# A change to a kernel

A Trainium2 kernel in raw Bass. Each change is traced through the code before it is run; then its result is given, and at the end why.

## The inputs

From the reference program:

~~~python
D_MODEL = 1024
BATCH = 1
SEQ = 256
DEPTH = 2
HEAD_DIM = 128
A_GROUPS = 4
A_GROUP_DIM = 128
A_WIDTH = A_GROUPS * A_GROUP_DIM
CHUNK = 128
NSA_HEADS = 8
NSA_KV_GROUPS = 2
NSA_WIDTH = NSA_HEADS * HEAD_DIM
NSA_KV_WIDTH = 3 * 2 * NSA_KV_GROUPS * HEAD_DIM
CMP_BLOCK = 32
CMP_STRIDE = 16
SLC_BLOCK = 64
N_SELECT = 16
WINDOW = 512
Q_BLOCK = 32
MEM_TOKENS = 256
MEM_HEADS = 4
MEM_WIDTH = MEM_HEADS * HEAD_DIM
ROPE_DIM = HEAD_DIM // 4
ROPE_THETA = 500000.0
EPS = 1e-6
NEG_INF = -1e30
FORCED_SCORE = 1e4
IN_SIZES = (A_WIDTH, A_WIDTH, A_WIDTH,
            NSA_WIDTH, NSA_WIDTH, NSA_HEADS * 3, NSA_KV_WIDTH,
            MEM_WIDTH, MEM_WIDTH,
            3 * D_MODEL)
D_IN = sum(IN_SIZES)
kernel_name = "hybrid_gmlp_nsa_memory_block"
_drawn_inputs = setup_inputs
def setup_inputs(seed: int = 0) -> dict:
    key = jax.random.key(seed)
    ks = jax.random.split(key, 24)
    f32 = jnp.float32
    def nrm(k, shape, scale):
        return jax.random.normal(k, shape, f32) * scale
    x = nrm(ks[0], (BATCH, SEQ, D_MODEL), 1.0)
    mem = nrm(ks[1], (BATCH, MEM_TOKENS, D_MODEL), 1.0)
    offsets = jax.random.randint(ks[2], (BATCH, 1), 0, 4096, dtype=jnp.int32)
    positions = offsets + jnp.arange(SEQ, dtype=jnp.int32)[None, :]
    return {
        "x": x,
        "mem": mem,
        "positions": positions,
        "norm_gain": 1.0 + nrm(ks[3], (DEPTH, D_MODEL), 0.05),
        "w_in": nrm(ks[4], (DEPTH, D_MODEL, D_IN), D_MODEL ** -0.5),
        "ln_v_gain": 1.0 + nrm(ks[5], (DEPTH, A_WIDTH), 0.05),
        "ln_v_bias": nrm(ks[6], (DEPTH, A_WIDTH), 0.02),
        "w_spatial": nrm(ks[7], (DEPTH, A_GROUPS, CHUNK, CHUNK), 0.5 * CHUNK ** -0.5),
        "b_spatial": 1.0 + nrm(ks[8], (DEPTH, A_GROUPS, CHUNK), 0.1),
        "cmp_pe_k": nrm(ks[9], (DEPTH, CMP_BLOCK, HEAD_DIM), 0.1),
        "cmp_w1_k": nrm(ks[10], (DEPTH, CMP_BLOCK, HEAD_DIM, HEAD_DIM), (CMP_BLOCK * HEAD_DIM) ** -0.5),
        "cmp_w2_k": nrm(ks[11], (DEPTH, HEAD_DIM, HEAD_DIM), HEAD_DIM ** -0.5),
        "cmp_pe_v": nrm(ks[12], (DEPTH, CMP_BLOCK, HEAD_DIM), 0.1),
        "cmp_w1_v": nrm(ks[13], (DEPTH, CMP_BLOCK, HEAD_DIM, HEAD_DIM), (CMP_BLOCK * HEAD_DIM) ** -0.5),
        "cmp_w2_v": nrm(ks[14], (DEPTH, HEAD_DIM, HEAD_DIM), HEAD_DIM ** -0.5),
        "mem_norm_gain": 1.0 + nrm(ks[15], (D_MODEL,), 0.05),
        "w_mem_kv": nrm(ks[16], (DEPTH, D_MODEL, 2 * MEM_WIDTH), D_MODEL ** -0.5),
        "w_branch_a": nrm(ks[17], (DEPTH, A_WIDTH, D_MODEL), A_WIDTH ** -0.5),
        "w_branch_b": nrm(ks[18], (DEPTH, NSA_WIDTH, D_MODEL), NSA_WIDTH ** -0.5),
        "w_branch_c": nrm(ks[19], (DEPTH, MEM_WIDTH, D_MODEL), MEM_WIDTH ** -0.5),
        "w_out": nrm(ks[20], (DEPTH, D_MODEL, D_MODEL), D_MODEL ** -0.5),
        "final_norm_gain": 1.0 + nrm(ks[21], (D_MODEL,), 0.05),
    }
def setup_inputs(seed=0):
    import zlib
    import numpy as np
    out = dict(_drawn_inputs(seed))
    spreads = {}
    factors = {'ln_v_gain': 7.064,
     'ln_v_bias': 28.478,
     'cmp_pe_k': 56.375,
     'cmp_pe_v': 4.681,
     'mem_norm_gain': 8.0,
     'cmp_w1_k': 2.865,
     'cmp_w2_k': 2.817}
    for name, (base, spread) in spreads.items():
        noise = np.random.default_rng([zlib.crc32(name.encode()), seed]).standard_normal(out[name].shape)
        drawn = base * np.exp(spread * noise) if base else spread * noise
        out[name] = __import__('jax').numpy.asarray(drawn.astype(out[name].dtype))
    for name, factor in factors.items():
        out[name] = (out[name] * factor).astype(out[name].dtype)
    return out
~~~

## The kernel

This version passes the check below. Parts that the changes do not touch are left out, as marked.

~~~python
from contextlib import ExitStack
import numpy as np
import concourse.bass as bass
from concourse import mybir
F32 = mybir.dt.float32
F32R = mybir.dt.float32r
I32 = mybir.dt.int32
ACT = mybir.ActivationFunctionType
ALU = mybir.AluOpType
AX = mybir.AxisListType
P = 128
D = 1024
S = 256
M = 256
DEPTH = 2
KT = D // P
HD = 128
# ... lines 18 to 23 left out
CB, CS = 32, 16
NCMP = 16
HALF = 16
ROT = 32
EPS = 1e-6
# ... lines 29 to 37 left out
CW = 1024
RAW = 4
SPL = 4
LEAD = 3
BLOCKS = (["MK0", "MK1", "MV0", "MV1", "KC", "VC", "KS", "KW", "VS", "VW", "AV0", "AV1", "AU0", "AU1", "AZ0", "AZ1",
           "WK0", "WK1", "WV0", "WV1", "Q0", "Q1", "Q2", "Q3", "CQ0", "CQ1", "CZ0", "CZ1", "BZ0", "BZ1", "BZ2", "BZ3"]
          + [f"MG{i}" for i in range(12)] + [f"BR{i}" for i in range(8)] + [f"OUT{i}" for i in range(4)])
AT = {name: i for i, name in enumerate(BLOCKS)}
NB = len(BLOCKS)
NC = 2 * NB
KIND = ["".join(c for c in name if c.isalpha()) for name in BLOCKS]
# ... lines 49 to 52 left out
UNITS = ([("mem", h) for h in range(MH)]
# ... lines 54 to 57 left out
PV_OF = {}
for _u, (_k, _h) in enumerate(UNITS):
# ... lines 60 to 65 stand in the diff
CMP_DIAG = {AT["WV0"]: 0, AT["Q0"]: 1}
CMP_TANH = {AT["WV0"]: 0, AT["Q0"]: 1}
CMP_OUT = {AT["WV1"]: 0, AT["Q1"]: 1}
OA_HI = {AT["WV0"]: 0, AT["WV1"]: 1}
N_COPY, N_ROPE, N_GATED = (count_before(k, NB) for k in (COPIED, ROPED, GATED))
# ... lines 71 to 76 left out
def trunk(nc, x, mem, positions, stream, par, rows, mem_gain, final_gain, rot_consts, out):
    ctx = ExitStack()
    with ctx:
        def sb(name, shape, dt=F32):
            return ctx.enter_context(nc.sbuf_tensor(name, shape, dt))
        def sem(name):
            return ctx.enter_context(nc.semaphore(name))
# ... lines 84 to 90 left out
        xs = sb("xs", [P, 2, D])
        h_hi = sb("h_hi", [P, KT, S], F32R)
        h_lo = sb("h_lo", [P, KT, S], F32R)
        o_hi = sb("o_hi", [P, 16, S], F32R)
        o_lo = sb("o_lo", [P, 16, S], F32R)
        gates = sb("gates", [P, 24, S])
        xn = gates[:, 0:8, :].rearrange("p a b -> p (a b)").rearrange("p (t d) -> p t d", t=2)
        mems = gates[:, 8:16, :].rearrange("p a b -> p (a b)").rearrange("p (t d) -> p t d", t=2)
# ... lines 99 to 124 left out
        pos = zt[0:ROT, 0:S].bitcast(I32)
        rc = sb("rc", [ROT, 2])
        pars = sb("pars", [P, NPAR])
        lnb = sb("lnb", [P, 3, AW])
        mgain = sb("mgain", [P, KT])
# ... lines 130 to 136 left out
        neg = sb("neg", [P, 2, NCMP + 2 * P], F32R)
        keep = sb("keep", [P, 2, NCMP])
# ... lines 139 to 144 stand in the diff
        stats = sb("stats", [P, 2, 6])
        mvar = sb("mvar", [P, 2, 2])
# ... lines 147 to 150 left out
        tc = bank("tc")
        pv = bank("pv")
# ... lines 153 to 165 stand in the diff
        tanh_m = sem("tanh_m")
        wg_split_hi, wg_split_lo = sem("wg_split_hi"), sem("wg_split_lo")
        g_mm, g_tanh, g_half, g_tr, g_ready = map(sem, ("g_mm", "g_tanh", "g_half", "g_tr", "g_ready"))
        v_stats, lstd_step, vn_scaled, vn_gained, vn_ready = map(
            sem, ("v_stats", "lstd_step", "vn_scaled", "vn_gained", "vn_ready"))
        ua_ready, mixed_a, oa_sum, oa_prod, oa_hi, oa_lo = map(
            sem, ("ua_ready", "mixed_a", "oa_sum", "oa_prod", "oa_hi", "oa_lo"))
        blk_ready, blk_hi, blk_lo = sem("blk_ready"), sem("blk_hi"), sem("blk_lo")
        diag_ready, cmp_sum, cmp_tanh, cmp_act, cmp_mm, cmp_ready = map(
            sem, ("diag_ready", "cmp_sum", "cmp_tanh", "cmp_act", "cmp_mm", "cmp_ready"))
        scores, maxed, expd, wstep, weighted = sem("scores"), sem("maxed"), sem("expd"), sem("wstep"), sem("weighted")
        turned, pt_ready, pv_done, o_prod, ob_hi, ob_lo = map(
            sem, ("turned", "pt_ready", "pv_done", "o_prod", "ob_hi", "ob_lo"))
        mix_prod, mix_add, mix_hi, mix_lo = sem("mix_prod"), sem("mix_add"), sem("mix_hi"), sem("mix_lo")
        x_added, fin = sem("x_added"), sem("fin")
        def after(eng, s, n):
# ... lines 182 to 188 stand in the diff
            return l * N_ROPE + count_before(ROPED, AT[name]) + 1
        def n_gated(l, name):
            return l * N_GATED + count_before(GATED, AT[name]) + 1
        def wait_evacuated(eng, l, b):
            p = b - 2
            while p >= 0 and KIND[p] in ("WK", "WV"):
# ... lines 195 to 200 left out
            if k in COPIED:
                eng.wait_ge(copied, n_copied(l, name))
# ... lines 203 to 238 left out
        def rope_view(b):
# ... lines 240 to 246 left out
            t = copy_target(b)[0:ROT]
            r = rot.rearrange("p (a n) -> p a n", a=2)
            return t, r, *[y[:, :].unsqueeze(1).to_broadcast([ROT, 2, S]) for y in (cosb, sinb)]
        block = ctx.enter_context(nc.Block())
        @block.sync
        def _(sp):
            def chunk(c):
# ... lines 254 to 264 stand in the diff
                    if l == 1:
                        sp.wait_ge(memory_out, 32)
# ... lines 267 to 273 stand in the diff
                        sp.dma_start(pars[:, :], par[l]).then_inc(pars_in, 16)
                        sp.dma_start(lnb[:, :, :], rows[l:l + 1].to_broadcast([P, 3, AW])).then_inc(pars_in, 16)
                    chunk(l * NC + i)
                    if l == 0 and i == 3:
                        sp.wait_ge(h_lo_done, KT)
                        sp.wait_ge(h_hi_done, KT)
                        sp.dma_start(memory_hi, o_hi[:, 0:KT, :].rearrange("p k m -> p (k m)").bitcast(F32)).then_inc(memory_out, 16)
                        sp.dma_start(memory_lo, o_lo[:, 0:KT, :].rearrange("p k m -> p (k m)").bitcast(F32)).then_inc(memory_out, 16)
            sp.wait_ge(oa_sum, 2 * DEPTH)
            sp.dma_start(lnb[:, 0:2, :].rearrange("p a n -> p (a n)"),
                         final_gain.to_broadcast([P, D])).then_inc(pars_in, 16)
            for t in range(2):
                sp.wait_ge(fin, t + 1)
                sp.dma_start(out[t * P:(t + 1) * P, :], xn[:, t, :]).then_inc(out_done, 16)
            sp.wait_ge(memory_out, 32)
            sp.wait_ge(out_done, 32)
        @block.tensor
        def _(pe):
            def three(dst, a_hi, a_lo, b_hi, b_lo, first, last):
                pe.matmul(dst, a_hi, b_hi, start=first, stop=False, skip_group_check=True)
# ... lines 294 to 311 stand in the diff
                if half == 0 and k not in ("WK", "WV"):
                    wait_evacuated(pe, l, b)
                p = pj[b % 2]
                whi, wlo = w_hi[:, s, :], w_lo[:, s, :]
                if k in ("WK", "WV"):
# ... lines 317 to 320 left out
                    part = 2 * (b - AT[k + "0"]) + half
                    for i in range(2):
                        l4 = 2 * part + i
                        mm = three(acc, bh[:, P * l4:P * l4 + P], bl[:, P * l4:P * l4 + P],
                                   whi[:, 512 * i:512 * i + 512], wlo[:, 512 * i:512 * i + 512],
                                   l4 == 0, l4 == 7)
                elif k in TOKEN_MAJOR:
                    ah, al = (o_hi, o_lo) if k == "MV" else (h_hi, h_lo)
                    for t in range(2):
                        for j in range(4):
                            kt = 4 * half + j
                            mm = three(p[:, 256 * t:256 * t + 256], ah[:, kt, P * t:P * t + P],
# ... lines 333 to 335 left out
                else:
                    for j in range(KT):
                        if k == "BR":
                            kt = KT * half + j
                            ah, al = o_hi, o_lo
                            if kt < 4:
                                dst, first, last = p[:, 0:256], kt == 0, kt == 3
                            elif kt < 12:
                                dst, first, last = p[:, 256:512], kt == 4, kt == 11
                            else:
                                dst, first, last = sc[:, 512 * (b % 2):512 * (b % 2) + 256], kt == 12, kt == 15
                        else:
# ... lines 348 to 353 stand in the diff
            def branch_gates(l):
                pe.wait_ge(wg_split_lo, l + 1)
                for j in range(KT):
                    mm = three(tr[0:24, 0:S], wg_hi[:, 24 * j:24 * j + 24], wg_lo[:, 24 * j:24 * j + 24],
                               h_hi[:, j, :], h_lo[:, j, :], j == 0, j == KT - 1)
                mm.then_inc(g_mm, 1)
            def turn_gates(l):
                pe.wait_ge(g_half, l + 1)
                for t in range(2):
                    mm = pe.transpose(tc[:, 24 * t:24 * t + 24], gt[:, P * t:P * t + P], ident[0:24, 0:24])
                mm.then_inc(g_tr, 1)
            def spatial(l):
                pe.wait_ge(vn_ready, 2 * (l + 1))
                pe.wait_ge(wsm, l + 1)
                for t, dst in enumerate((mi, pv)):
                    for g in range(AG):
                        mm = pe.matmul(dst[:, P * g:P * g + P], vn[:, t, P * g:P * g + P],
                                       pars[:, PAR["ws"]][:, P * g:P * g + P], start=True, stop=True)
# ... lines 372 to 377 stand in the diff
            def compress_out(l, i):
# ... lines 379 to 381 left out
                else:
                    pe.wait_ge(cmp_ready, 2 * l + 1)
                    for g in range(GROUPS):
                        mm = pe.matmul(tc[0:NCMP, HD * g:HD * g + HD], hs[:, NCMP * g:NCMP * g + NCMP],
                                       pars[:, PAR["w2_v"]], start=True, stop=True)
                    mm.then_inc(cmp_mm, 1)
            def score(l, u):
                kind, h = UNITS[u]
                if u == 0:
# ... lines 391 to 396 stand in the diff
                                       start=True, stop=True)
                    mm.then_inc(scores, 1)
# ... lines 399 to 409 left out
                else:
                    for j in range(2):
                        pe.matmul(sc[:, 512 * j:512 * j + 272], q[:, h + j, 0:P], keys[:, g, 0:272],
                                  start=True, stop=False)
                        mm = pe.matmul(sc[:, 512 * j:512 * j + 272], identr[:, :], neg[:, 0, :],
                                       start=False, stop=True)
                    mm.then_inc(scores, 1)
            def turn(l, u):
# ... lines 418 to 420 left out
                if kind == "mem":
                    pm = probs_mem()
                    for kt in range(2):
                        for t in range(2):
                            mm = pe.transpose(tr[:, 256 * kt + P * t:256 * kt + P * t + P],
# ... lines 426 to 433 left out
                for j in range(n):
                    at = P * (h % REP + j)
                    mm = pe.transpose(tc[0:NCMP, at:at + P], probs[:, j, 0:NCMP], ident[:, :])
                mm.then_inc(turned, 1)
            def values(l, u):
# ... lines 439 to 444 left out
                if kind == "mem":
                    for kt in range(2):
                        mm = pe.matmul(pv[:, 0:256], mv[:, kt, P * h:P * h + P], pt[:, kt, 0:256],
                                       start=kt == 0, stop=kt == 1)
                    mm.then_inc(pv_done, 1)
# ... lines 450 to 453 left out
                for kt in tiles:
                    for br in range(2):
                        pe.matmul(pv[:, :], vals[:, kt, br, HD * g:HD * g + HD], pt[:, 2 * br + kt, :],
                                  start=first, stop=False)
                        first = False
                pe.matmul(pv[:, :], vcmp[:, HD * g:HD * g + HD], ptc[:, :], start=False, stop=True).then_inc(pv_done, 1)
# ... lines 460 to 475 stand in the diff
                        pe.wait_ge(blk_lo, 2 * l + 2)
                    if b == AT["BR0"]:
# ... lines 478 to 480 left out
                    if KIND[b] == "BR":
                        if b - AT["BR0"] >= 2:
                            pe.wait_ge(mix_prod, 8 * l + b - AT["BR0"] - 1)
# ... lines 484 to 489 stand in the diff
                        spatial(l)
# ... lines 491 to 513 left out
        def _(act):
            def split(c):
                if c >= DEPTH * NC:
                    return
                act.wait_ge(raw_in[c % RAW], 16 * (c // RAW + 1))
                if c >= SPL:
# ... lines 520 to 536 stand in the diff
                    wait_block(act, n - 2, AT["OUT3"])
                for k in range(KT):
                    act.wait_ge(h_tr, 4 * n + k // 2 + 1)
                    act.activation(hi[:, k, :], banks[k // 2][:, 256 * (k % 2):256 * (k % 2) + 256], ACT.Copy,
                                   scale=gain[:, k:k + 1]).then_inc(h_hi_done, 1)
            def first_half(l, b):
                k = KIND[b]
# ... lines 544 to 560 left out
            def exps(l, u):
# ... lines 562 to 564 left out
                if kind == "mem":
                    pm = probs_mem()
                    for t in range(2):
                        ins = act.activation(pm[:, t, :], sc[:, 256 * t:256 * t + 256], ACT.Exp,
                                             bias=negmax[:, 0, t:t + 1], accum_out=sums[:, 0, t:t + 1])
                elif kind == "late":
                    act.activation(probs[:, 0, 0:NCMP], sc[:, 0:NCMP], ACT.Exp, bias=negmax[:, 0, 0:1],
                                   accum_out=sums[:, 0, 0:1])
                    for br in range(2):
                        a = NCMP + P * br
                        ins = act.activation(probs[:, :, a:a + P], sc2[:, :, a:a + P], ACT.Exp,
                                             bias=negmax[:, 0, br + 1:br + 2], accum_out=sums[:, 0, br + 1:br + 2])
                else:
                    for j in range(2):
                        for i, (a, e) in enumerate(((0, NCMP), (NCMP, NCMP + P), (NCMP + P, NCMP + 2 * P))):
                            ins = act.activation(probs[:, j, a:e], sc[:, 512 * j + a:512 * j + e], ACT.Exp,
# ... lines 581 to 602 left out
            def out_hi(l, u):
                i = PV_OF[u]
                act.wait_ge(o_prod, l * NPV + i + 1)
                act.activation(out_place(o_hi, u), out_source(u), ACT.Copy).then_inc(ob_hi, 1)
# ... lines 607 to 620 stand in the diff
                    s = b - FIRST_SLOT
                    split(c + LEAD)
# ... lines 623 to 628 left out
                    if b == AT["MV0"]:
                        act.wait_ge(pars_in, 32 * (l + 1))
                        after(act, g_mm, l)
                        act.activation(wg_hi[:, :], pars[:, PAR["wg"]], ACT.Copy).then_inc(wg_split_hi, 1)
                    if b == AT["AV1"]:
                        act.wait_ge(g_mm, l + 1)
                        act.activation(gt, tr[0:24, 0:S], ACT.Tanh, scale=0.5).then_inc(g_tanh, 1)
# ... lines 636 to 639 left out
                    if b in BLK_HI:
# ... lines 641 to 644 left out
                        act.activation(o_hi[:, 4 * i:4 * i + 4, :].rearrange("p a b -> p (a b)"),
                                       blk.rearrange("p l g n -> p (l g n)"), ACT.Copy).then_inc(blk_hi, 1)
                    if b in CMP_DIAG:
                        i = CMP_DIAG[b]
                        after(act, cmp_sum, 2 * l + i)
                        for j in range(4):
# ... lines 651 to 661 stand in the diff
                        act.activation(hst[:, :], tr[:, 0:32], ACT.Tanh, scale=0.5).then_inc(cmp_tanh, 1)
                    if b in CMP_OUT:
# ... lines 664 to 670 left out
                    if b in OA_HI:
                        t = OA_HI[b]
                        act.wait_ge(oa_prod, 2 * l + t + 1)
                        act.activation(o_hi[:, 0:4, P * t:P * t + P], oa_view(t), ACT.Copy).then_inc(oa_hi, 1)
                    if 0 <= s < NU:
# ... lines 676 to 684 stand in the diff
            def split(c):
                if c >= DEPTH * NC:
                    return
                dve.wait_ge(hi_done, c + 1)
                if c >= SPL:
                    dve.wait_ge(chunk_used, c - SPL + 1)
# ... lines 691 to 700 stand in the diff
                    dve.wait_ge(h_hi_done, KT * n + k - k % 2 + 2)
                    dve.scalar_tensor_tensor(lo[:, k, :], banks[k // 2][:, 256 * (k % 2):256 * (k % 2) + 256],
                                             gain[:, k:k + 1], hi[:, k, :].bitcast(F32), ALU.mult,
                                             ALU.subtract).then_inc(h_lo_done, 1)
            def shuffle(l, b):
                i = l * N_ROPE + count_before(ROPED, b)
                dve.wait_ge(copied, n_copied(l, BLOCKS[b]))
# ... lines 708 to 752 left out
            def add_out(l, i):
                b = AT["OUT0"] + i
                wait_block(dve, l, b)
                xv = xs[:, :, 256 * i:256 * i + 256]
                dve.tensor_tensor(xv, pj[b % 2][:, :].rearrange("p (t n) -> p t n", t=2), xv, ALU.add)\
                   .then_inc(x_added, 1)
# ... lines 759 to 777 left out
            def weigh(l, u):
# ... lines 779 to 798 left out
                for j in range(m):
                    dve.scalar_tensor_tensor(probs[:, j, 0:NCMP], probs[:, j, 0:NCMP], weight[:, j, 0:1],
                                             keep[:, tile, :], ALU.mult, ALU.mult)
                    for br in range(2):
                        a = NCMP + P * br
                        v = probs[:, :, a:a + P] if late else probs[:, j, a:a + P]
                        ins = dve.tensor_scalar(v, v, weight[:, j, br + 1:br + 2], None, ALU.mult)
                ins.then_inc(weighted, 1)
            def out_product(l, u):
# ... lines 808 to 812 left out
                if kind == "mem":
                    dve.wait_ge(gated, n_gated(l, "CZ1"))
                    dve.scalar_tensor_tensor(ot[:, 0:256], pv[:, 0:256], 0.25, zc[:, h, :], ALU.mult, ALU.mult)\
# ... lines 816 to 820 left out
                dve.scalar_tensor_tensor(ot[:, :].rearrange("p (h n) -> p h n", h=REP),
# ... lines 822 to 827 stand in the diff
            dve.wait_ge(angle, 1)
            dve.tensor_scalar(ang, cosb[:, :], rc[:, 0:1], None, ALU.mult).then_inc(angle, 1)
            dve.wait_ge(angle, 2)
            dve.tensor_scalar(turns, ang, INV_TWO_PI, ROUND, ALU.mult, ALU.add).then_inc(angle, 1)
            dve.wait_ge(angle, 3)
            dve.tensor_scalar(turns, turns, ROUND, None, ALU.subtract).then_inc(angle, 1)
            for i, part in enumerate((TWO_PI_HI, TWO_PI_MID, TWO_PI_LO)):
                dve.wait_ge(angle, 4 + i)
                dve.scalar_tensor_tensor(ang, turns, -part, ang, ALU.mult, ALU.add).then_inc(angle, 1)
            dve.wait_ge(angle, 7)
            dve.tensor_scalar(sinb[:, :], ang, PI_IN, -PI_IN, ALU.min, ALU.max).then_inc(angle, 1)
            dve.wait_ge(angle, 8)
# ... lines 840 to 850 stand in the diff
            for l in range(DEPTH):
                for b in range(NB):
# ... lines 853 to 858 stand in the diff
                        norm_lo(1 + l, h_hi, h_lo, pars[:, PAR["gain"]])
                    if 1 <= s <= NU:
# ... lines 861 to 867 stand in the diff
                        maxima(l, s)
                    if b > 0 and KIND[b - 1] in ROPED:
                        shuffle(l, b - 1)
                    if b > 0 and KIND[b - 1] in GATED:
# ... lines 872 to 877 stand in the diff
                                          ALU.subtract).then_inc(wg_split_lo, 1)
                    if b == AT["AV1"]:
                        dve.wait_ge(g_tanh, l + 1)
                        dve.tensor_scalar(gt, gt, 0.5, 0.5, ALU.mult, ALU.add).then_inc(g_half, 1)
# ... lines 882 to 885 left out
                    if b in (AT["WK1"], AT["WV0"]):
# ... lines 887 to 889 left out
                        after(dve, oa_prod, 2 * l + t)
                        dve.tensor_tensor(ot[:, :], (mi, pv)[t][:, :], lnb[:, 2, :], ALU.add).then_inc(oa_sum, 1)
                    if b in CMP_TANH:
                        i = CMP_TANH[b]
                        dve.wait_ge(cmp_tanh, 2 * l + i + 1)
                        after(dve, cmp_mm, 2 * l + i)
# ... lines 896 to 915 stand in the diff
                pool.wait_ge(shuffled, i + 1)
                pool.tensor_tensor(r, r, si, ALU.mult).then_inc(rope_step, 1)
                pool.tensor_tensor(t, t, co, ALU.mult).then_inc(rope_step, 1)
                pool.wait_ge(rope_step, 2 * i + 2)
                pool.tensor_tensor(t, t, r, ALU.add).then_inc(roped, 1)
            def make_blocks(l, i):
                if i == 0:
                    pool.wait_ge(roped, n_roped(l, "KC"))
# ... lines 924 to 929 left out
                for part in range(2):
                    for g in range(GROUPS):
                        ins = pool.tensor_tensor(blk[:, CS * part:CS * part + CS, g, 0:NCMP - 1],
# ... lines 933 to 935 left out
                    ins.then_inc(blk_ready, 1)
                pool.memset(blk[:, :, :, NCMP - 1:NCMP], 0.0).then_inc(blk_ready, 1)
            def split_blocks(l, i):
                pool.wait_ge(blk_hi, 2 * l + i + 1)
                pool.tensor_tensor(o_lo[:, 4 * i:4 * i + 4, :].rearrange("p a b -> p (a b)"),
                                   blk.rearrange("p l g n -> p (l g n)"),
                                   o_hi[:, 4 * i:4 * i + 4, :].rearrange("p a b -> p (a b)").bitcast(F32),
                                   ALU.subtract).then_inc(blk_lo, 1)
            pool.memset(ident[:, :], 0.0).then_inc(const_step, 1)
            pool.memset(fold[:, :], 0.0).then_inc(const_step, 1)
# ... lines 946 to 954 stand in the diff
                pool.wait_ge(const_step, 6 + j)
# ... lines 956 to 962 left out
                                   channel_multiplier=1).then_inc(const_step, 1)
# ... lines 964 to 970 stand in the diff
            for br in range(2):
# ... lines 972 to 978 stand in the diff
                    if b == AT["MK0"]:
                        inverse_root(1 + l)
                        pool.wait_ge(pars_in, 32 * (l + 1))
# ... lines 982 to 984 left out
                    if b > 0 and KIND[b - 1] in ROPED:
# ... lines 986 to 1027 left out
                    if 1 <= b - AT["BR0"] <= 8:
# ... lines 1029 to 1033 left out
                        pool.tensor_tensor(mix[:, 0, :], mix[:, 0, :], mix[:, 2, :], ALU.add).then_inc(mix_add, 1)
                        pool.wait_ge(mix_hi, n + 1)
                        pool.tensor_tensor(h_lo[:, i, :], mix[:, 0, :], h_hi[:, i, :].bitcast(F32),
                                           ALU.subtract).then_inc(mix_lo, 1)
            inverse_root(DEPTH + 1)
def lay_out(a):
    w_in, w_kv, w1k, w1v = a["w_in"], a["w_mem_kv"], a["cmp_w1_k"], a["cmp_w1_v"]
    branch = np.concatenate([a["w_branch_a"], a["w_branch_b"], a["w_branch_c"]], axis=1)
    kv0 = 3 * AW + 2 * D + 24
    cq0 = kv0 + 6 * GROUPS * HD
    start = {"AU": 0, "AV": AW, "AZ": 2 * AW, "Q": 3 * AW, "BZ": 3 * AW + D, "CQ": cq0, "CZ": cq0 + AW,
             "MG": cq0 + 2 * AW}
    for i, k in enumerate(("KC", "VC", "KS", "VS", "KW", "VW")):
# ... lines 1047 to 1055 stand in the diff
                elif k == "BR":
                    w = branch[l, D * half:D * half + D, P * i:P * i + P]
                    chunk = w.reshape(KT, P, P).transpose(1, 0, 2)
                else:
                    if k in ("MK", "MV"):
                        w = w_kv[l][:, (AW if k == "MV" else 0) + 256 * i:][:, :256]
                    elif k == "OUT":
                        w = a["w_out"][l][:, 256 * i:256 * i + 256]
                    else:
                        w = w_in[l][:, start[k] + 256 * i:][:, :256]
                    if k in TOKEN_MAJOR:
# ... lines 1067 to 1073 stand in the diff
        par[l, :, PAR["gain"]] = a["norm_gain"][l].reshape(KT, P).T
        par[l, :, PAR["pe_k"]] = a["cmp_pe_k"][l].T
        par[l, :, PAR["pe_v"]] = a["cmp_pe_v"][l].T
        par[l, :, PAR["wg"]] = w_in[l][:, g0:g0 + 24].reshape(KT, P, 24).transpose(1, 0, 2).reshape(P, KT * 24)
        par[l, :, PAR["w2_k"]] = a["cmp_w2_k"][l]
        par[l, :, PAR["w2_v"]] = a["cmp_w2_v"][l]
        par[l, :, PAR["ws"]] = a["w_spatial"][l].transpose(2, 0, 1).reshape(P, AG * P)
    rows = np.stack([a["ln_v_gain"], a["ln_v_bias"], a["b_spatial"].reshape(DEPTH, AW)], axis=1)
    freq = np.float32(THETA) ** (-np.arange(0, ROT, 2, dtype=np.float32) / np.float32(ROT))
    rot_consts = np.stack([np.concatenate([freq, freq]), np.repeat(np.float32([-1, 1]), HALF)], axis=1)
# ... lines 1084 to 1101 left out
~~~

## The check

Each version is built for the chip and then run in the instruction-level simulator with its race detector on. The run must end, and the outputs must be finite and agree with the reference within bounds. A version can fail by a data race, a semaphore race, a deadlock, NaN or inf, wrong values, a read of memory that it has not written, or a refusal by the build. The simulator fills memory that was never written with NaN and refuses most reads of bytes that still belong to an earlier tile. The race detector takes semaphore waits and drains, with what follows from them, as order. Queue order serves between TensorE's matmuls and transposes, except in the row-tile case below; on another engine it does not order a compute instruction's write after an earlier compute instruction's read, whatever the distance. It also counts as data races, when nothing orders them, two engines on one PSUM bank and 32-partition quadrant, reads included; two matmuls from different row tiles of one tiling mode into one bank and quadrant; and two Pool instructions in which different Q7 cores both read or both write the same 16 partitions, the cores being counted from each operand's start partition. A wait on an engine's compute instruction covers its earlier compute instructions. Most reads of SBUF or PSUM bytes last written under another tensor's name are refused, padding included.

## Change 1, to the kernel above

~~~diff
--- before.py
+++ after.py
@@ -60,6 +60,10 @@
     if _k == "mem" or (_k == "late" and _h % REP == REP - 1) or (_k == "early" and _h % REP == 2):
         PV_OF[_u] = len(PV_OF)
 NPV = len(PV_OF)
+def halves(b):
+    if b in (AT["OUT0"], AT["OUT1"]):
+        return [(AT["OUT0"], b - AT["OUT0"]), (AT["OUT1"], b - AT["OUT0"])]
+    return [(b, 0), (b, 1)]
 def count_before(kinds, b):
     return sum(k in kinds for k in KIND[:b])
 BLK_HI = {AT["VS"]: 0, AT["AU0"]: 1}
@@ -139,6 +143,7 @@
         diag = sb("diag", [P, HD])
         hs = sb("hs", [P, 32])
         hst = sb("hst", [P, 32])
+        sq = sb("sq", [P, 2, 4])
         ss = sb("ss", [P, 2])
         rstd = sb("rstd", [P, 2])
         minus_half = sb("minus_half", [P, 2])
@@ -153,13 +158,14 @@
         mi = bank("mi")
         sc2 = sc[:, :].rearrange("p (j n) -> p j n", j=2)
         raw_in = [sem(f"raw_in{i}") for i in range(RAW)]
-        x_in, mem_in, consts_in, pars_in, memory_in = map(sem, ("x_in", "mem_in", "consts_in", "pars_in", "memory_in"))
+        mem_in = [sem("mem_in0"), sem("mem_in1")]
+        x_in, consts_in, pars_in, memory_in = map(sem, ("x_in", "consts_in", "pars_in", "memory_in"))
         memory_out, out_done = sem("memory_out"), sem("out_done")
         hi_done, lo_done, chunk_used = sem("hi_done"), sem("lo_done"), sem("chunk_used")
         consts = sem("consts")
         wsm = sem("wsm")
         angle, trig, tables, const_step, mean_sq = map(sem, ("angle", "trig", "tables", "const_step", "mean_sq"))
-        squares, rstd_ready, xn_ready = sem("squares"), sem("rstd_ready"), sem("xn_ready")
+        summed, squares, rstd_ready, xn_ready = sem("summed"), sem("squares"), sem("rstd_ready"), sem("xn_ready")
         h_tr, h_hi_done, h_lo_done = sem("h_tr"), sem("h_hi_done"), sem("h_lo_done")
         copied, shuffled, roped, rope_step = sem("copied"), sem("shuffled"), sem("roped"), sem("rope_step")
         tanh_z, gated = sem("tanh_z"), sem("gated")
@@ -182,7 +188,7 @@
             if n > 0:
                 eng.wait_ge(s, n)
         def wait_block(eng, l, b):
-            eng.wait_ge(chunk_used, l * NC + 2 * b + 2)
+            eng.wait_ge(chunk_used, l * NC + (2 * b + 3 if b == AT["OUT0"] else 2 * b + 2))
         def n_copied(l, name):
             return l * N_COPY + count_before(COPIED, AT[name]) + 1
         def n_roped(l, name):
@@ -254,11 +260,7 @@
                 if c >= RAW:
                     sp.wait_ge(lo_done, c - RAW + 1)
                 sp.dma_start(raw[:, c % RAW, :], stream[c]).then_inc(raw_in[c % RAW], 16)
-            sp.dma_start(mems, mem.rearrange("(t p) d -> p t d", p=P)).then_inc(mem_in, 16)
-            sp.dma_start(mgain[:, :], mem_gain).then_inc(consts_in, 16)
-            sp.dma_start(rc[:, :], rot_consts).then_inc(consts_in, 16)
-            sp.dma_start(pos, positions.to_broadcast([ROT, S])).then_inc(consts_in, 16)
-            sp.dma_start(xs[:, :, :], x.rearrange("(t p) d -> p t d", p=P)).then_inc(x_in, 16)
+            sp.dma_start(mems[:, 0, :], mem[0:P, :]).then_inc(mem_in[0], 16)
             for l in range(DEPTH):
                 if l:
                     wait_block(sp, l - 1, AT["BR7"])
@@ -267,7 +269,9 @@
                     sp.dma_start(o_hi[:, 0:KT, :].rearrange("p k m -> p (k m)").bitcast(F32), memory_hi).then_inc(memory_in, 16)
                     sp.dma_start(o_lo[:, 0:KT, :].rearrange("p k m -> p (k m)").bitcast(F32), memory_lo).then_inc(memory_in, 16)
                 for i in range(NC):
-                    if i == 0:
+                    if l == 0 and i == 2:
+                        sp.dma_start(xs[:, :, :], x.rearrange("(t p) d -> p t d", p=P)).then_inc(x_in, 16)
+                    if i == 3:
                         after(sp, cmp_ready, 2 * l)
                         after(sp, oa_sum, 2 * l)
                         after(sp, h_lo_done, KT * (l + 1) if l else 0)
@@ -294,18 +298,20 @@
                 pe.matmul(dst, a_lo, b_hi, start=False, stop=False, skip_group_check=True)
                 return pe.matmul(dst, a_hi, b_lo, start=False, stop=last, skip_group_check=True)
             def transposes_in(n, src):
-                pe.wait_ge(xn_ready, 2 * (n + 1))
                 if n == 0:
-                    pe.wait_ge(consts, 8)
+                    pe.wait_ge(consts, 2)
                 banks = [sc[:, 0:512], sc[:, 512:1024], tr, tc]
-                for j in range(4):
-                    for k in range(2):
-                        for t in range(2):
+                for t in range(2):
+                    pe.wait_ge(xn_ready, 2 * n + t + 1)
+                    for j in range(4):
+                        for k in range(2):
                             mm = pe.transpose(banks[j][:, 256 * k + P * t:256 * k + P * t + P],
                                               src[:, t, (2 * j + k) * P:(2 * j + k + 1) * P], ident[:, :])
-                    mm.then_inc(h_tr, 1)
-            def work(l, b, half):
-                c = l * NC + 2 * b + half
+                        if t:
+                            mm.then_inc(h_tr, 1)
+            def work(l, step, part):
+                c = l * NC + 2 * step + part
+                b, half = halves(step)[part]
                 s = c % SPL
                 k = KIND[b]
                 pe.wait_ge(lo_done, c + 1)
@@ -348,6 +354,8 @@
                             kt = j
                             ah, al = (o_hi, o_lo) if k == "MK" else (h_hi, h_lo)
                             dst, first, last = p[:, 256 * half:256 * half + 256], j == 0, j == KT - 1
+                            if half == 0 and (b == AT["KC"] or (l == 0 and b == 0)):
+                                pe.wait_ge(h_lo_done, KT * (l + 1 if b else 0) + kt + 1)
                         wh, wl = whi[:, P * j:P * j + P], wlo[:, P * j:P * j + P]
                         mm = three(dst, wh, wl, ah[:, kt, :], al[:, kt, :], first, last)
                 mm.then_inc(chunk_used, 1)
@@ -372,6 +380,8 @@
                     mm.then_inc(mixed_a, 1)
             def compress_sum(l, i):
                 pe.wait_ge(diag_ready, 2 * l + i + 1)
+                if l == 0 and i == 0:
+                    pe.wait_ge(consts, 9)
                 pe.wait_ge(g_ready, l + 1)
                 after(pe, cmp_act, 2 * l + i)
                 pe.matmul(tr[:, 0:32], diag[:, :], fold[:, :], start=True, stop=True).then_inc(cmp_sum, 1)
@@ -391,6 +401,8 @@
                     pe.wait_ge(diag_ready, 2 * l + 2)
                     pe.wait_ge(copied, n_copied(l, "CQ1"))
                 after(pe, expd, l * NU + u)
+                if l == 0 and u == 0:
+                    pe.wait_ge(consts, 9)
                 if kind == "mem":
                     for t in range(2):
                         mm = pe.matmul(sc[:, 256 * t:256 * t + 256], cq[:, h, P * t:P * t + P], mk[:, h, :],
@@ -460,16 +472,11 @@
             for l in range(DEPTH):
                 if l == 0:
                     transposes_in(0, mems)
-                    pe.wait_ge(h_lo_done, KT)
-                    pe.wait_ge(h_hi_done, KT)
                 else:
                     pe.wait_ge(memory_in, 32 * l)
                 for b in range(NB):
                     if b == AT["MV1"]:
                         transposes_in(1 + l, xn)
-                    if b == AT["KC"]:
-                        pe.wait_ge(h_lo_done, KT * (l + 2))
-                        pe.wait_ge(h_hi_done, KT * (l + 2))
                     if b == AT["WK0"]:
                         pe.wait_ge(blk_lo, 2 * l + 1)
                     if b == AT["WV0"]:
@@ -484,6 +491,8 @@
                         else:
                             pe.wait_ge(expd, NU * (l + 1))
                     if b == AT["OUT0"]:
+                        pe.wait_ge(mix_lo, 8 * l + 4)
+                    if b == AT["OUT1"]:
                         pe.wait_ge(mix_lo, 8 * (l + 1))
                     work(l, b, 0)
                     if b == AT["WK0"]:
@@ -520,17 +529,21 @@
                     act.wait_ge(chunk_used, c - SPL + 1)
                 act.activation(w_hi[:, c % SPL, :], raw[:, c % RAW, :], ACT.Copy).then_inc(hi_done, 1)
             def square(n, src):
-                if n == 0:
-                    act.wait_ge(mem_in, 16)
-                elif n == 1:
+                if n == 1:
                     act.wait_ge(x_in, 16)
-                else:
-                    act.wait_ge(x_added, 4 * (n - 1))
-                after(act, rstd_ready, n)
-                after(act, xn_ready, 2 * n)
+                    act.wait_ge(xn_ready, 2)
                 for t in range(2):
+                    if n == 0:
+                        act.wait_ge(mem_in[t], 16)
                     act.activation(xn[:, t, :], src[:, t, :], ACT.Square,
-                                   accum_out=ss[:, t:t + 1]).then_inc(squares, 1)
+                                   accum_out=sq[:, t, 0:1]).then_inc(squares, 1)
+            def square_part(l, i):
+                act.wait_ge(x_added, 4 * l + i + 1)
+                a = 256 * i
+                for t in range(2):
+                    ins = act.activation(xn[:, t, a:a + 256], xs[:, t, a:a + 256], ACT.Square,
+                                         accum_out=sq[:, t, i:i + 1])
+                ins.then_inc(squares, 1)
             def norm_hi(n, hi, gain):
                 banks = [sc[:, 0:512], sc[:, 512:1024], tr, tc]
                 if n >= 2:
@@ -607,14 +620,21 @@
             def mix_high(l, i):
                 act.wait_ge(mix_add, 2 * (8 * l + i + 1))
                 act.activation(h_hi[:, i, :], mix[:, 0, :], ACT.Copy).then_inc(mix_hi, 1)
+            act.dma_start(mems[:, 1, :], mem[P:2 * P, :]).then_inc(mem_in[1], 16)
+            act.dma_start(mgain[:, :], mem_gain).then_inc(consts_in, 16)
+            act.dma_start(rc[:, :], rot_consts).then_inc(consts_in, 16)
+            act.dma_start(pos, positions.to_broadcast([ROT, S])).then_inc(consts_in, 16)
+            act.wait_ge(consts, 1)
+            square(0, mems)
+            split(0)
+            for c in range(1, LEAD):
+                split(c)
+            act.wait_ge(consts_in, 48)
+            norm_hi(0, o_hi, mgain)
+            square(1, xs)
             act.wait_ge(angle, 10)
             act.activation(rot[:, 0:S], sinb[:, :], ACT.Sin)
             act.activation(rot[:, S:2 * S], cosb[:, :], ACT.Sin).then_inc(trig, 1)
-            split(0)
-            square(0, mems)
-            for c in range(1, LEAD):
-                split(c)
-            norm_hi(0, o_hi, mgain)
             for l in range(DEPTH):
                 for b in range(NB):
                     c = l * NC + 2 * b
@@ -651,11 +671,7 @@
                             ins = act.activation(diag[32 * j:32 * j + 32, :],
                                                  sc[32 * j:32 * j + 32, 512 * i + P * j:512 * i + P * j + P], ACT.Copy)
                         ins.then_inc(diag_ready, 1)
-                    if b == AT["OUT0"]:
-                        mix_high(l, 7)
                     split(c + LEAD + 1)
-                    if b == 0:
-                        square(1 + l, xs)
                     if b in CMP_TANH:
                         i = CMP_TANH[b]
                         act.wait_ge(cmp_sum, 2 * l + i + 1)
@@ -676,9 +692,14 @@
                         exps(l, s)
                     if s - 2 in PV_OF:
                         out_hi(l, s - 2)
-                    if 1 <= b - AT["BR0"] < 8:
+                    if 1 <= b - AT["BR0"] <= 8:
                         mix_high(l, b - AT["BR0"] - 1)
-            square(DEPTH + 1, xs)
+                    if b == AT["OUT2"]:
+                        square_part(l, 0)
+                        square_part(l, 1)
+                    if b == AT["OUT3"]:
+                        square_part(l, 2)
+                square_part(l, 3)
         @block.vector
         def _(dve):
             swap = [(i + HALF) % ROT for i in range(ROT)]
@@ -691,10 +712,15 @@
                 dve.tensor_tensor(w_lo[:, c % SPL, :], raw[:, c % RAW, :], w_hi[:, c % SPL, :].bitcast(F32),
                                   ALU.subtract).then_inc(lo_done, 1)
             def normalise(n, src, dst):
-                dve.wait_ge(rstd_ready, n + 1)
                 for t in range(2):
+                    dve.wait_ge(rstd_ready, 2 * n + t + 1)
                     dve.tensor_scalar(dst[:, t, :], src[:, t, :], rstd[:, t:t + 1], None, ALU.mult)\
                        .then_inc(xn_ready, 1)
+            def row_sums(n):
+                for t in range(2):
+                    dve.wait_ge(squares, 2 * n + t + 1 if n < 2 else 4 * n)
+                    after(dve, rstd_ready, 2 * n)
+                    dve.tensor_reduce(ss[:, t:t + 1], sq[:, t, :], AX.X, ALU.add).then_inc(summed, 1)
             def norm_lo(n, hi, lo, gain):
                 banks = [sc[:, 0:512], sc[:, 512:1024], tr, tc]
                 for k in range(KT):
@@ -822,6 +848,12 @@
                                          pv[:, :].rearrange("p (h n) -> p h n", h=REP), 0.25,
                                          zb[:, REP * g:REP * g + REP, P * t:P * t + P], ALU.mult, ALU.mult)\
                    .then_inc(o_prod, 1)
+            row_sums(0)
+            normalise(0, mems, mems)
+            for c in range(LEAD):
+                split(c)
+            norm_lo(0, o_hi, o_lo, mgain)
+            row_sums(1)
             ang, turns = rot[:, 0:S], rot[:, S:2 * S]
             dve.wait_ge(consts_in, 48)
             dve.tensor_copy(cosb[:, :], pos).then_inc(angle, 1)
@@ -840,11 +872,6 @@
             dve.scalar_tensor_tensor(cosb[:, :], sinb[:, :], -1.0, sinb[:, :], ALU.mult, ALU.max).then_inc(angle, 1)
             dve.wait_ge(angle, 9)
             dve.tensor_scalar(cosb[:, :], cosb[:, :], -1.0, float(np.pi / 2), ALU.mult, ALU.add).then_inc(angle, 1)
-            split(0)
-            normalise(0, mems, mems)
-            for c in range(1, LEAD):
-                split(c)
-            norm_lo(0, o_hi, o_lo, mgain)
             dve.wait_ge(trig, 1)
             dve.tensor_copy(cosb[:, :], rot[:, S:2 * S]).then_inc(tables, 1)
             dve.tensor_scalar(sinb[:, :], rot[:, 0:S], rc[:, 1:2], None, ALU.mult).then_inc(tables, 1)
@@ -853,6 +880,8 @@
                     c = l * NC + 2 * b
                     s = b - FIRST_SLOT
                     split(c + LEAD)
+                    if b == AT["MK0"] and l:
+                        row_sums(1 + l)
                     if b == AT["MK1"]:
                         normalise(1 + l, xs, xn)
                     if b == AT["MV1"]:
@@ -861,7 +890,7 @@
                         weigh(l, s - 1)
                     if 1 <= b - AT["BR0"] <= 8:
                         mix_products(l, b - AT["BR0"] - 1)
-                    if 1 <= b - AT["OUT0"]:
+                    if 2 <= b - AT["OUT0"]:
                         add_out(l, b - AT["OUT0"] - 1)
                     split(c + LEAD + 1)
                     if 0 <= s < NU:
@@ -872,6 +901,8 @@
                         gate(l, b - 1)
                     if s - 2 in PV_OF:
                         out_product(l, s - 2)
+                    if b == AT["OUT1"]:
+                        add_out(l, 0)
                     if b == AT["KC"]:
                         dve.wait_ge(wg_split_hi, l + 1)
                         dve.tensor_tensor(wg_lo[:, :], pars[:, PAR["wg"]], wg_hi[:, :].bitcast(F32),
@@ -896,20 +927,25 @@
                         dve.scalar_tensor_tensor(hs[:, :], hst[:, :], 1.0, tr[:, 0:32], ALU.add, ALU.mult)\
                            .then_inc(cmp_act, 1)
                 add_out(l, 3)
-            dve.wait_ge(rstd_ready, DEPTH + 2)
+            row_sums(DEPTH + 1)
             dve.wait_ge(pars_in, 32 * DEPTH + 16)
             for t in range(2):
+                dve.wait_ge(rstd_ready, 2 * (DEPTH + 1) + t + 1)
                 dve.scalar_tensor_tensor(xn[:, t, :], xs[:, t, :], rstd[:, t:t + 1],
                                          lnb[:, 0:2, :].rearrange("p a n -> p (a n)"), ALU.mult, ALU.mult)\
                    .then_inc(fin, 1)
         @block.gpsimd
         def _(pool):
             def inverse_root(n):
-                pool.wait_ge(squares, 2 * (n + 1))
-                after(pool, xn_ready, 2 * n)
-                pool.tensor_scalar(ss[:, :], ss[:, :], 1.0 / D, EPS, ALU.mult, ALU.add).then_inc(mean_sq, 1)
-                pool.wait_ge(mean_sq, n + 1)
-                pool.tensor_tensor(rstd[:, :], ss[:, :], minus_half[:, :], ALU.pow).then_inc(rstd_ready, 1)
+                for t in range(2):
+                    i = 2 * n + t
+                    pool.wait_ge(summed, i + 1)
+                    after(pool, xn_ready, 2 * n)
+                    pool.tensor_scalar(ss[:, t:t + 1], ss[:, t:t + 1], 1.0 / D, EPS, ALU.mult, ALU.add)\
+                        .then_inc(mean_sq, 1)
+                    pool.wait_ge(mean_sq, i + 1)
+                    pool.tensor_tensor(rstd[:, t:t + 1], ss[:, t:t + 1], minus_half[:, t:t + 1], ALU.pow)\
+                        .then_inc(rstd_ready, 1)
             def rope(l, b):
                 i = l * N_ROPE + count_before(ROPED, b)
                 t, r, co, si = rope_view(b)
@@ -946,9 +982,11 @@
             pool.memset(keep[:, :, :], 1.0).then_inc(const_step, 1)
             pool.memset(ot[:, :], 0.0).then_inc(const_step, 1)
             pool.memset(minus_half[:, :], -0.5).then_inc(const_step, 1)
+            pool.memset(sq[:, :, :], 0.0).then_inc(consts, 1)
             pool.wait_ge(const_step, 5)
             pool.affine_select(out=ident[:, :], in_=ident[:, :], compare_op=ALU.not_equal, fill=1.0, base=0,
                                pattern=[[-1, P]], channel_multiplier=1).then_inc(consts, 1)
+            inverse_root(0)
             for j in range(4):
                 pool.affine_select(out=fold[:, :], in_=fold[:, :], compare_op=ALU.not_equal, fill=1.0,
                                    base=-32 * j, pattern=[[-1, 32]], channel_multiplier=1).then_inc(const_step, 1)
@@ -964,7 +1002,7 @@
             pool.affine_select(out=ot[:, P:2 * P], in_=ot[:, P:2 * P], compare_op=ALU.is_ge, fill=NEG, base=0,
                                pattern=[[-1, P]], channel_multiplier=1).then_inc(const_step, 1)
             pool.wait_ge(const_step, 14)
-            pool.wait_ge(consts, 1)
+            pool.wait_ge(consts, 2)
             pool.tensor_copy(identr[:, :], ident[:, :]).then_inc(consts, 1)
             for t in range(2):
                 pool.tensor_copy(neg[:, t, 0:NCMP], mv0[:, t, :]).then_inc(consts, 1)
@@ -972,7 +1010,6 @@
                 a = NCMP + P * br
                 pool.tensor_copy(neg[:, 0, a:a + P], ot[:, P:2 * P]).then_inc(consts, 1)
                 pool.tensor_copy(neg[:, 1, a:a + P], ot[:, 2 * P:3 * P]).then_inc(consts, 1)
-            inverse_root(0)
             for l in range(DEPTH):
                 for b in range(NB):
                     s = b - FIRST_SLOT
@@ -1047,9 +1084,10 @@
         start[k] = kv0 + i * GROUPS * HD
     stream = np.empty((DEPTH, NC, P, CW), np.float32)
     for l in range(DEPTH):
-        for b, (name, k) in enumerate(zip(BLOCKS, KIND)):
-            i = int(name[len(k):] or 0)
-            for half in range(2):
+        for step in range(NB):
+            for part, (b, half) in enumerate(halves(step)):
+                k = KIND[b]
+                i = int(BLOCKS[b][len(k):] or 0)
                 if k in ("WK", "WV"):
                     w = (w1k if k == "WK" else w1v)[l, 8 * (2 * i + half):8 * (2 * i + half) + 8]
                     chunk = w.transpose(1, 0, 2)
@@ -1067,7 +1105,7 @@
                         chunk = w[512 * half:512 * half + 512].reshape(4, P, 256).transpose(1, 0, 2)
                     else:
                         chunk = w[:, P * half:P * half + P].reshape(KT, P, P).transpose(1, 0, 2)
-                stream[l, 2 * b + half] = chunk.reshape(P, CW)
+                stream[l, 2 * step + part] = chunk.reshape(P, CW)
     par = np.empty((DEPTH, P, NPAR), np.float32)
     g0 = 3 * AW + 2 * D
     for l in range(DEPTH):
~~~

### Trace

1. The diff, hunk by hunk.
- `halves(b)`: the two chunks of steps OUT0 and OUT1 become (OUT0,0),(OUT1,0) and (OUT0,1),(OUT1,1).
- `sq` [P,2,4]: 32 bytes per partition. `mem_in` splits in two; `summed` is new.
- `wait_block`: OUT0 counts `2*b+3`.
- SP: half of `mem` first, x before chunk 2, pars at i == 3.
- PE: transposes go token tile by token tile; `consts` is 2 early and 9 later; `h_lo_done` is waited per k inside `work`; `mix_lo` splits in two.
- ACT: squares into `sq`, `square_part`, startup DMAs, prologue reordered, `mix_high(l,7)` later.
- DVE: `row_sums`, prologue reordered, `add_out(l,0)` moved behind `split(c + LEAD + 1)` at OUT1.
- Pool: `sq` memset, `inverse_root` per tile and earlier. `lay_out` follows `halves`.

2. Startup order. ACT issues its DMAs, waits `consts` 1, then squares. Can that count mean anything but the memset? The memset of `sq` is Pool's first `consts` increment; ident's follows it on the same queue. Pool then waits `summed` 1. DVE starts with `row_sums(0)`, which waits `squares` 1 and 2. ACT's two squares wait `mem_in[0]` (SP) and `mem_in[1]` (ACT's own DMA), both issued. `minus_half` is the fifth const_step memset, and `pool.wait_ge(const_step, 5)` precedes its read. DVE gets rstd_ready 1 and 2, PE gets xn_ready 1 and 2, and ACT reaches `norm_hi(0)` after splits 0 to 2. SP issues chunks 0 to 2 with no wait, as c < RAW. The startup closes without a cycle.

3. Statistics counts. Squares: 2 for n=0, 2 for n=1, then one per `square_part`, four per layer. `row_sums(2)` waits 8 = 4+4; `row_sums(3)` waits 12 = 4+8. Summed, mean_sq and rstd_ready rise by two per n; the final waits of 7 and 8 match n=3. Pool's `xn_ready` waits are 2, 4, 6, each the sum of prior normalises.
Is `ss` overwritten while Pool reads it? `after(dve, rstd_ready, 2 * n)` covers the earlier pow reads. Columns 1 to 3 of `sq` are zero for n=0 and 1, by the memset that `consts` 1 orders before ACT, and thence DVE. All four columns are rewritten in each layer.

4. Reuse of `sq` and `xn`. `square(1)` rewrites `sq[:, t, 0:1]` after `xn_ready` 2; DVE ran `row_sums(0)` before that increment. The same wait chains back to ACT's first squares, so the second write of `xn` is ordered too. `square_part(0,i)` waits `x_added`, later on DVE than `row_sums(1)`; layer 1's waits on x_added 5 and up follow `row_sums(2)`.
`xn` is gates 0:8. Can `square_part(l,0)` overwrite gates still in use? Its x_added comes from DVE after `mix_products(l,7)`, and `add_out(l,0)` waits chunk_used of step OUT1 part 0, which PE starts only after `mix_lo` 8(l+1). DVE and Pool users are both behind it. The xs columns it reads were just added; the next layer's add is behind `squares`.

5. Early transposes and banks. For t=0, PE writes all four banks; for t=1 it increments `h_tr` after each bank j. The `if t:` stands at the j level, giving four increments per n. ACT then reads bank j while PE works on later banks; DVE reads the pair only after both h_hi increments. The skill page on PSUM states that a PE write and a reader collide per bank and quadrant; here the banks differ.
For n=1, PE may start after xn_ready 3. DVE increments that after `norm_lo(0)`, whose waits cover ACT's reads. For n=2, xn_ready 5 follows DVE's last mix reads and, through squares 8, ACT's.

6. Per-k waits. MK0 in layer 0 waits `h_lo_done` kt+1 on half 0 only; by its end the count is 8. KC waits 8(l+1)+kt+1, i.e. 9..16 and 17..24, ending at the removed `KT * (l + 2)`. Does dropping `h_hi_done` expose h_hi? DVE's h_lo k follows `h_hi_done` KT*n+k-k%2+2, at least k+1 of that round, so h_hi k is written. MV1, between the transposes and KC, reads o_hi only.

7. Weakened `consts`. Count of all: sq, ident, identr, two masks, four copies = 9. `fold` is read in `compress_sum`, which waits 9 at first use; identr and neg are read in `score`, which waits 9 at u=0. DVE writes `ot` at WK1 while Pool used it as scratch: DVE's rstd_ready 3 wait comes from `inverse_root(1)`, after all constants on Pool. `keep` has the same cover. The definition of `mv0` is left out, so its aliasing rests unseen.

8. OUT arithmetic. OUT0 is block 52, pj[0]; OUT1 is 53, pj[1]; NC = 112. Layer 0 chunks: 104 = (52,0), 105 = (53,0), 106 = (52,1), 107 = (53,1). OUT0 finishes at chunk_used 107 = 2*52+3; OUT1 at 108 = 2*53+2. Slots use `c % SPL` with c from step and part, and `lay_out` writes `2 * step + part` with the same pairing. OUT half 0 reads kt 0..3, hence mix_lo 8l+4; half 1 reads 4..7 after 8(l+1). Accumulations interleave between two banks, so neither start clears the other's bits.

9. Deadlock around OUT. At b=52, DVE splits 107 (chunk_used 104), runs `mix_products(7)`, then splits 108 (chunk_used 105). PE's chunk 104 needs four mix_lo, whose mix_high calls ran by ACT b=48. Chunk 105 needs BR7 evacuated, already done by DVE. ACT splits 107 and 108, then runs `mix_high(l,7)`, so moving it past `split(c+LEAD+1)` closes no cycle. At b=53 both split 110 after chunk_used 107, which needs only mix_lo 8. DVE then adds OUT0 before step OUT2 needs pj[0]. At b=54 DVE's `add_out(l,1)` precedes split 112, which needs chunk_used 109. ACT's `square_part` 0 and 1 need x_added 1 and 2; part 2 follows at b=55 and part 3 after the block loop, inside the l loop.

10. Layer 1 and pars. Pool waits pars_in 64 at MK0; SP issues pars before chunk 115 after cmp_ready 2, oa_sum 2 and h_lo_done 16, all layer 0 events. DVE's `row_sums(2)` follows split 115, for which ACT already ran `square_part(0,3)`. The x load stands before chunk 2 with no new wait, and ACT's `square(1)` waits x_in. The mgain read is behind consts_in 48, the full sum of three DMAs, which suits the skill page on DMA: only the full increment means that data landed.

11. Angle chain. DVE starts it after `row_sums(1)`; ACT waits angle 10 after `square(1)`, so each side's need precedes its wait. pos is read after consts_in 48. The [P,1] Pool operands start at partition 0 in SBUF, so no core overlap differs.

12. Weighing. No fault found. The riskiest access is `square_part` writing `xn` over gates while the output blocks run; it is closed by `act.wait_ge(x_added, 4 * l + i + 1)` behind chunk_used 107 and mix_lo 8(l+1). Left-out aliases and evacuation lines are the residual doubt. The forecast is a pass.

Verdict before the run: it passes the check (chance of passing: 86 in 100).

### Result

The version passed the check.

## Why change 1 passed

A near version failed with a data race:

~~~text
RaceCondition: Single-core race (core 0)
READ(mgain) without proper synchronization with prior op WRITE(mgain) that updates consts_in to 16, but this READ only waited on consts_in >= 0. The prior op is SDMA packets on HWDGE queue of Activation (qActDynamicHW) engines 0,1,2,3,4,5,6,7,8,9,10,11,12,13,14,15 (#1 on engine 0).
Prior Instruction I-6612 : ACT DMACopy out=[dt.float32@mgain_set:[[8, 128], [1, 8]]] in=[dt.float32@in_mem_gain_set:[[8, 128], [1, 8]]] queue=qActDynamicHW mode=Copy oob_is_err=True cce_op=AluOpType.bypass single_packet=False ant_dge_precooked=True  update:S[consts_in]+=16
[cut]
~~~

From that version to this one:

~~~diff
--- before.py
+++ after.py
@@ -630,4 +630,5 @@
             for c in range(1, LEAD):
                 split(c)
+            act.wait_ge(consts_in, 48)
             norm_hi(0, o_hi, mgain)
             square(1, xs)
@@ -718,5 +719,5 @@
             def row_sums(n):
                 for t in range(2):
-                    dve.wait_ge(squares, 2 * n + t + 1 if n < 2 else 4 * n - 4 + 4)
+                    dve.wait_ge(squares, 2 * n + t + 1 if n < 2 else 4 * n)
                     after(dve, rstd_ready, 2 * n)
                     dve.tensor_reduce(ss[:, t:t + 1], sq[:, t, :], AX.X, ALU.add).then_inc(summed, 1)
@@ -1084,7 +1085,8 @@
     stream = np.empty((DEPTH, NC, P, CW), np.float32)
     for l in range(DEPTH):
-        for b, (name, k) in enumerate(zip(BLOCKS, KIND)):
-            i = int(name[len(k):] or 0)
-            for half in range(2):
+        for step in range(NB):
+            for part, (b, half) in enumerate(halves(step)):
+                k = KIND[b]
+                i = int(BLOCKS[b][len(k):] or 0)
                 if k in ("WK", "WV"):
                     w = (w1k if k == "WK" else w1v)[l, 8 * (2 * i + half):8 * (2 * i + half) + 8]
@@ -1104,5 +1106,5 @@
                     else:
                         chunk = w[:, P * half:P * half + P].reshape(KT, P, P).transpose(1, 0, 2)
-                stream[l, 2 * b + half] = chunk.reshape(P, CW)
+                stream[l, 2 * step + part] = chunk.reshape(P, CW)
     par = np.empty((DEPTH, P, NPAR), np.float32)
     g0 = 3 * AW + 2 * D
~~~

The easiest break was at startup. The old ACT prologue waited `angle` 10 before `norm_hi(0, o_hi, mgain)`. DVE's angle chain begins with `dve.wait_ge(consts_in, 48)`, so ACT's read of `mgain` was ordered behind its load indirectly.

The change moves `norm_hi(0, ...)` above `act.wait_ge(angle, 10)`, which removes that cover. The mgain DMA is also now issued from ACT's own queue. `act.wait_ge(consts_in, 48)` restores the order: three DMAs of 16 each, so 48 can only mean that all three have landed.

The near version lacks that wait. It also still lays `stream` out by block instead of following `halves`, but that is host-side data placement and cannot order a read of `mgain`; its `4 * n - 4 + 4` equals `4 * n`. Its message names the result of the missing wait: READ(mgain) "only waited on consts_in >= 0" against the DMACopy on qActDynamicHW. Issuing the load from the engine that reads it orders nothing; the Trainium skill's DMA page states that the full completion count is what shows that the data has landed. The message does not print the reading instruction; it is likely ACT's first activation in `norm_hi(0)`.

DVE also reads `mgain` in `norm_lo(0, ...)` before its own `consts_in` wait. It is covered through `h_hi_done`, which ACT raises only after the new wait.

The remaining counts agree: squares 2, 2, then 4 a layer against `4 * n`, and OUT0 at `2 * b + 3`, 107 in layer 0.

On a chip. No chip run of this version is shown, and a pass in the simulator leaves that open.

The trace in hindsight. The forecast was right. One phrase of step 6 is wrong: MV1 does not read "o_hi only", since `ah, al = (o_hi, o_lo) if k == "MV"` reads `o_lo` too; it reads neither `h_hi` nor `h_lo`, so the step's conclusion stands. Step 10 decided the real risk: the mgain read "is behind consts_in 48, the full sum of three DMAs", 3 × 16. It did not spell out DVE's cover through `h_hi_done`. Step 12 ranked a different access as riskiest; its closing line also holds, as chunk_used 107 includes chunk 106, run after `mix_lo` 8(l+1). The pass settles, for the simulator, step 7's doubt about `mv0` and step 12's about unseen aliases and evacuation lines; those rested on left-out code.

To carry over. When a prologue is reordered, list which loads each moved read was ordered behind only through another engine's chain, and, where the move removes that cover, check that a wait for the full DMA count, direct or through another engine's chain, replaces it. Issuing a load from the reader's own queue does not by itself replace such a wait, direct or through another engine's chain.
